# A change to a kernel

A Trainium2 kernel in raw Bass. Each change is traced through the code before it is run; then its result is given, and at the end why.

## The inputs

From the reference program:

~~~python
D_MODEL = 1024
BATCH = 1
SEQ = 512
DEPTH = 2
DEC_BATCH = 8
DEC_SEQ = 8
PAST_LEN = 1024
PAGE_SIZE = 128
HEAD_DIM = 64
POOL_WINDOWS = (2, 4, 8, 16)
POOL_GROUP = D_MODEL // 16
POOL_WIDTH = POOL_GROUP * len(POOL_WINDOWS)
POOL_BUF = max(POOL_WINDOWS) - 1
ATT_WIDTH = 3 * D_MODEL // 8
ATT_HEADS = ATT_WIDTH // HEAD_DIM
DILATED_GROUPS = ((128, 1), (512, 4), (2048, 16))
ATT_BUF = max(w for w, _ in DILATED_GROUPS)
ROPE_DIM = HEAD_DIM // 4
ROPE_THETA = 500000.0
NEG_INF = -1e30
RWKV_WIDTH = 3 * D_MODEL // 8
RWKV_HEADS = RWKV_WIDTH // HEAD_DIM
DECAY_LORA = 64
ICLR_LORA = 64
GATE_LORA = 128
RWKV_PROJ = 3 * RWKV_WIDTH + DECAY_LORA + ICLR_LORA + GATE_LORA
GN_EPS = HEAD_DIM * 1e-5
MIX_WIDTH = POOL_WIDTH + ATT_WIDTH + RWKV_WIDTH
IN_WIDTH = POOL_WIDTH + 3 * ATT_WIDTH + RWKV_PROJ
N_KEYS = 128
N_EXPERTS = N_KEYS * N_KEYS
PEER_HEADS = 8
PEER_TOPK = 16
PEER_QDIM = 256
PEER_BLOCK = 128
RMS_EPS = 1e-6
~~~

The reference program's inputs, by name, type and shape:

~~~text
x_prompt: float32 [1, 512, 1024]
x_sample: float32 [8, 8, 1024]
state_pool: float32 [2, 8, 15, 256]
cache_k: float32 [2, 8, 1024, 6, 64]
cache_v: float32 [2, 8, 1024, 6, 64]
state_shift: float32 [2, 8, 1408]
state_wkv: float32 [2, 8, 6, 64, 64]
norm1_g: float32 [2, 1024]
norm2_g: float32 [2, 1024]
final_g: float32 [1024]
w_in: float32 [2, 1024, 2816]
w_out: float32 [2, 1024, 1024]
pool_w: float32 [2, 4, 64, 64]
pool_scale: float32 [2, 256]
rwkv_mu: float32 [2, 1408]
rwkv_w0: float32 [2, 384]
rwkv_w_up: float32 [2, 64, 384]
rwkv_a0: float32 [2, 384]
rwkv_a_up: float32 [2, 64, 384]
rwkv_g_up: float32 [2, 128, 384]
rwkv_k_k: float32 [2, 384]
rwkv_k_a: float32 [2, 384]
rwkv_r_k: float32 [2, 6, 64]
rwkv_ln_w: float32 [2, 384]
rwkv_ln_b: float32 [2, 384]
peer_wq: float32 [2, 1024, 2048]
peer_subkeys: float32 [2, 8, 2, 128, 128]
peer_u: float32 [2, 16384, 1024]
peer_v: float32 [2, 16384, 1024]
~~~

## The kernel

This version passes the check below. Parts that the changes do not touch are left out, as marked.

~~~python
from contextlib import ExitStack, contextmanager
from collections import namedtuple
import numpy as np
import concourse.bass as bass
from concourse import mybir
# ... lines 6 to 11 stand in the diff
P = 128
LAYERS = 2
D = 1024
KD = D // P
TP_, TS_ = 512, 64
T = TP_ + TS_
HALF = T // 2
NT = 5
ROWS = [P, P, P, P, TS_]
REQ, STEPS = 8, 8
PAST = 1024
HD = 64
HEADS = 6
PAIRS = HEADS // 2
RMS_EPS = 1e-6
GN_EPS = HD * 1e-5
POOL_BUF = 15
NEG = -1e30
BQ, BK, BV, BR = 2, 5, 8, 11
NB_IN = 22
NB_RW = NB_IN - BR
CH = 32
NCH = TP_ // CH
# ... lines 35 to 40 stand in the diff
NG = NKEY // EG
UNIT = 64
NU = T // UNIT
def _count():
    n = 0
    while True:
        yield n
        n += 1
_serial = _count()
class Parts:
    pass
def sbuf(nc, name, shape, dt):
    return nc.sbuf_tensor(f"{name}_{next(_serial)}", shape, dt)
def psum(nc, name, shape, dt):
    return nc.psum_tensor(f"{name}_{next(_serial)}", shape, dt)
class Steps:
    def __init__(self, eng, sem):
        self.eng, self.sem, self.n = eng, sem, 0
    def link(self, ins):
        ins.then_inc(self.sem, 1)
        self.n += 1
        self.eng.wait_ge(self.sem, self.n)
@contextmanager
def stage(nc, *names):
    with ExitStack() as ctx:
        sems = namedtuple("Semaphores", names)(*(ctx.enter_context(nc.semaphore(f"{n}_{next(_serial)}")) for n in names))
        with nc.Block() as block:
            yield block, sems
        with nc.Block() as tidy:
            @tidy.sync
            def _(sp):
                for sem in sems:
                    sp.sem_clear(sem)
# ... lines 74 to 76 left out
        def _(sp):
            for n, (dst, src) in enumerate(c):
                sp.dma_start(dst, src).then_inc(s.loaded, 16)
            sp.wait_ge(s.loaded, 16 * len(c))
def norm_transpose(nc, m, gain):
    with ExitStack() as ctx:
# ... lines 83 to 89 left out
        with stage(nc, "squares", "eps_added", "rooted", "dve_step", "scaled", "turned", "gained", "hi",
                   "lo") as (block, s):
            @block.scalar
            def _(act):
# ... lines 94 to 101 left out
                for n in range(2 * NT):
                    i, r, k = n // 2, ROWS[n // 2], 4 * (n % 2)
                    act.wait_ge(s.gained, n + 1)
                    nc.scalar.activation(m.x_hi[:, k:k + 4, i * P:i * P + r], xg[:, n % 2, :, 0:r],
                                         ACT.Copy).then_inc(s.hi, 1)
            @block.vector
            def _(dve):
                st = Steps(dve, s.dve_step)
                for i, r in enumerate(ROWS):
                    dve.wait_ge(s.squares, i + 1)
                    nc.vector.tensor_scalar(ssq[0:r, i:i + 1], ssq[0:r, i:i + 1], 1.0 / D, RMS_EPS,
                                            ALU.mult, ALU.add).then_inc(s.eps_added, 1)
# ... lines 114 to 118 left out
                def low(n):
                    i, r, k = n // 2, ROWS[n // 2], 4 * (n % 2)
                    dve.wait_ge(s.hi, n + 1)
                    nc.vector.tensor_tensor(m.x_lo[:, k:k + 4, i * P:i * P + r], xg[:, n % 2, :, 0:r],
                                            m.x_hi[:, k:k + 4, i * P:i * P + r].bitcast(F32), ALU.subtract
                                            ).then_inc(s.lo, 1)
                for n in range(2 * NT):
                    i, r, k = n // 2, ROWS[n // 2], 4 * (n % 2)
                    dve.wait_ge(s.turned, n + 1)
                    if n >= 2:
                        dve.wait_ge(s.lo, n - 1)
                    nc.vector.tensor_tensor(xg[:, n % 2, :, 0:r], ps[:, n % 4, :, 0:r],
                                            gain[:, k:k + 4].unsqueeze(2).to_broadcast([P, 4, r]),
# ... lines 132 to 136 left out
            def _(pe):
                for n in range(2 * NT):
                    i, r = n // 2, ROWS[n // 2]
                    pe.wait_ge(s.scaled, i + 1)
                    if n >= 4:
                        pe.wait_ge(s.gained, n - 3)
                    for q in range(4):
                        k = 4 * (n % 2) + q
                        ins = nc.tensor.transpose(ps[:, n % 4, q, 0:r], xn[0:r, i, k * P:(k + 1) * P],
                                                  m.ident[0:r, 0:r])
                    ins.then_inc(s.turned, 1)
def three_passes(nc, out, w_hi, w_lo, x_hi, x_lo, first, last):
    nc.tensor.matmul(out, w_lo, x_hi, start=first, stop=False)
    nc.tensor.matmul(out, w_hi, x_lo, start=False, stop=False)
    return nc.tensor.matmul(out, w_hi, x_hi, start=False, stop=last)
def project(nc, m, w, blocks, out):
    odd = blocks % 2
    with ExitStack() as ctx:
        wb = ctx.enter_context(sbuf(nc, "proj_w", [P, 2, KD, P], F32))
        w_hi = ctx.enter_context(sbuf(nc, "proj_w_hi", [P, 2, KD, P], F32R))
        w_lo = ctx.enter_context(sbuf(nc, "proj_w_lo", [P, 2, KD, P], F32R))
        ps = ctx.enter_context(psum(nc, "proj_ps", [P, 4, 512], F32))
        with stage(nc, "even_in", "odd_in", "hi", "lo", "made", "copied_lo", "copied_hi") as (block, s):
            landed = (s.even_in, s.odd_in)
            @block.sync
            def _(sp):
                for j in range(2):
                    sp.dma_start(wb[:, j], w[j]).then_inc(landed[j], 16)
                def refill(i, j):
                    sp.wait_ge(s.lo, i * 2 + (j + 1))
                    sp.dma_start(wb[:, j], w[i * 2 + (2 + j)]).then_inc(landed[j], 16)
                with sp.Fori(0, blocks // 2 - 1) as i:
                    for j in range(2):
                        refill(i, j)
                if odd:
                    refill(blocks // 2 - 1, 0)
            @block.tensor
            def _(pe):
                def body(i, first, js=(0, 1)):
                    for j in js:
                        pe.wait_ge(s.lo, i * 2 + (j + 1))
                        for half in range(2):
# ... lines 179 to 184 left out
                            ins.then_inc(s.made, 1)
# ... lines 186 to 191 left out
            def _(act):
                def split(i, j, first=False):
                    act.wait_ge(landed[j], i * 16 + 16)
                    if not first:
                        act.wait_ge(s.made, i * 4 + (2 * j - 2))
                    nc.scalar.activation(w_hi[:, j], wb[:, j], ACT.Copy).then_inc(s.hi, 1)
                def copy(i, j):
                    act.wait_ge(s.made, i * 4 + (2 * j + 1))
                    nc.scalar.activation(out[:, bass.ds(i * 2 + j, 1), 0:HALF],
                                         ps[:, 2 * j:2 * j + 1, 0:HALF], ACT.Copy).then_inc(s.copied_lo, 1)
# ... lines 202 to 214 left out
            def _(dve):
                def split(i, j):
                    dve.wait_ge(s.hi, i * 2 + (j + 1))
                    nc.vector.tensor_tensor(w_lo[:, j], wb[:, j], w_hi[:, j].bitcast(F32),
                                            ALU.subtract).then_inc(s.lo, 1)
                def copy(i, j):
                    dve.wait_ge(s.made, i * 4 + (2 * j + 2))
                    nc.vector.tensor_copy(out[:, bass.ds(i * 2 + j, 1), HALF:T],
                                          ps[:, 2 * j + 1:2 * j + 2, 0:HALF]).then_inc(s.copied_hi, 1)
# ... lines 224 to 235 left out
def rotate(nc, m):
    with ExitStack() as ctx:
# ... lines 238 to 240 left out
        with stage(nc, "swapped", "mixed", "dve_step", "v_turned", "v_copied", "stored") as (block, s):
# ... lines 242 to 259 left out
            def _(dve):
                st = Steps(dve, s.dve_step)
                for b in range(6):
# ... lines 263 to 268 left out
                    nc.vector.tensor_tensor(m.proj[:, BQ + b, :], m.proj[:, BQ + b, :], tmp[:],
                                            ALU.add).then_inc(s.mixed, 1)
                    dve.wait_ge(s.mixed, b + 1)
            @block.scalar
            def _(act):
                for i, r in enumerate(ROWS):
                    act.wait_ge(s.v_turned, i + 1)
                    nc.scalar.activation(m.v_tok[0:r, i, :], vps[0:r, i % 2, 0:PAIRS * P], ACT.Copy).then_inc(s.v_copied, 1)
            @block.sync
            def _(sp):
                sp.wait_ge(s.mixed, 6)
                sp.dma_start(m.dram.out_k[m.l], m.proj[:, BK:BK + PAIRS, :]).then_inc(s.stored, 16)
                sp.dma_start(m.dram.out_v[m.l], m.proj[:, BV:BV + PAIRS, :]).then_inc(s.stored, 16)
                sp.wait_ge(s.stored, 32)
def pool(nc, m):
    WP = POOL_BUF + TP_
    WS = POOL_BUF + STEPS
    with ExitStack() as ctx:
# ... lines 287 to 296 left out
        with stage(nc, "zeroed", "loaded", "dve_step", "differed", "mapped", "filled", "scaled",
# ... lines 298 to 314 left out
            def _(dve):
# ... lines 316 to 326 left out
                for x, sm, tm, wd in ((xp, sp_, tp_, WP), (xs, ss_, ts_, WS)):
                    for a in range(2):
                        for o in range(2):
# ... lines 330 to 334 left out
                            while done < win:
                                lo = 2 * done - 1
# ... lines 337 to 345 left out
                nc.vector.tensor_tensor(diff[:], diff[:], m.proj[:, 0:2, :], ALU.subtract).then_inc(s.differed, 1)
# ... lines 347 to 352 left out
            def _(pe):
                pe.wait_ge(s.differed, 1)
                for n in range(4):
                    a, half = n // 2, n % 2
                    nc.tensor.matmul(ps[:, n, 0:HALF], w[:, a, :], diff[:, a, half * HALF:(half + 1) * HALF],
                                     start=True, stop=True).then_inc(s.mapped, 1)
def attend_prompt(nc, m):
    units = [(qt, h) for qt in range(4) for h in range(HEADS)]
    with ExitStack() as ctx:
# ... lines 362 to 366 left out
        s_ps = ctx.enter_context(psum(nc, "att_sps", [P, 2, TP_], F32))
        t_ps = ctx.enter_context(psum(nc, "att_tps", [P, 2, 4, P], F32))
        o_ps = ctx.enter_context(psum(nc, "att_ops", [P, 2, 512], F32))
        with stage(nc, "counts_in", "scored", "maxed", "expd", "normed", "turned", "turned_in", "valued",
                   "out_in", "dve_step") as (block, s):
            @block.sync
            def _(sp):
                sp.dma_start(lc[:], m.dram.count_prompt).then_inc(s.counts_in, 16)
            @block.tensor
            def _(pe):
                def scores(u):
# ... lines 378 to 382 left out
                    nc.tensor.matmul(s_ps[:, u % 2, 0:n], m.proj[o:o + 64, BQ + c, qt * P:(qt + 1) * P],
                                     m.proj[o:o + 64, BK + c, 0:n], start=True, stop=True).then_inc(s.scored, 1)
# ... lines 385 to 404 left out
            def _(act):
# ... lines 406 to 413 left out
                for u, (qt, h) in enumerate(units):
# ... lines 415 to 419 left out
                    nc.scalar.activation(pt[:, u % 2, 0:qt + 1, :], t_ps[:, u % 2, 0:qt + 1, :],
                                         ACT.Copy).then_inc(s.turned_in, 1)
            @block.vector
            def _(dve):
                st = Steps(dve, s.dve_step)
                dve.wait_ge(s.counts_in, 16)
                def mask_max(u):
                    qt = units[u][0]
                    n = (qt + 1) * P
                    dve.wait_ge(s.scored, u + 1)
# ... lines 430 to 455 left out
def attend_sample(nc, m):
# ... lines 457 to 460 left out
    with ExitStack() as ctx:
# ... lines 462 to 471 left out
        s_ps = ctx.enter_context(psum(nc, "dec_sps", [P, 2, 3, 512], F32))
# ... lines 473 to 477 left out
        with stage(nc, "counts_in", "k_in0", "k_in1", "v_in0", "v_in1", "q_in", "scored", "maxed", "expd", "turned",
# ... lines 479 to 481 left out
            def _(sp):
                def keys(b):
# ... lines 484 to 486 left out
                def values(b):
# ... lines 488 to 602 left out
def rwkv_prepare(nc, m, r):
    rw = m.proj_rw[:]
    halves = [(c, half, slice(half * HALF, (half + 1) * HALF)) for c in range(PAIRS) for half in range(2)]
    with ExitStack() as ctx:
# ... lines 607 to 621 left out
        with stage(nc, "loaded", "shifted", "stored", "dve_step", "act_step", "gates_in", "w_up", "w_read",
# ... lines 623 to 625 left out
            def _(sp):
                for dst, src in ((shift[:], m.dram.state_shift[m.l]), (mu[:], m.dram.rwkv_mu[m.l]), (vec[:], m.dram.rwkv_vec[m.l]),
                                 (wa_up[:], m.dram.rwkv_wa[m.l]), (g_up[:], m.dram.rwkv_g[m.l])):
                    sp.dma_start(dst, src).then_inc(s.loaded, 16)
                sp.wait_ge(s.lasts, 2)
                sp.dma_start(m.dram.p_shift[m.l], last_p[:]).then_inc(s.stored, 16)
                sp.dma_start(m.dram.s_shift[m.l], last_s[:]).then_inc(s.stored, 16)
                sp.wait_ge(s.stored, 32)
# ... lines 634 to 689 left out
            def _(dve):
                st = Steps(dve, s.dve_step)
                def split(x, lo, hi):
# ... lines 693 to 738 left out
def rwkv_tile(nc, m, r, tile, w, masks, chunks):
# ... lines 740 to 746 left out
    with ExitStack() as ctx:
        def sb(name, shape):
            return ctx.enter_context(sbuf(nc, name, shape, F32))
# ... lines 750 to 763 left out
            ux, vx, ox = (sb("rt_" + n, [w, 2, REQ, HD]) for n in ("ux", "vx", "ox"))
# ... lines 765 to 774 left out
        with stage(nc, *names) as (block, s):
            @block.vector
            def _(dve):
# ... lines 778 to 788 left out
                for h in range(HEADS):
# ... lines 790 to 796 left out
                    nc.vector.tensor_tensor(tt[:, h, :], n_m[:, h, 0, :], m.ident[0:w, 0:w],
                                            ALU.add).then_inc(s.gram_in, 1)
                for k in range(levels):
                    for h in range(HEADS):
                        dve.wait_ge(s.folded, HEADS * k + h + 1)
                        nc.vector.tensor_tensor(tt[:, h, :], tt[:, h, :], ps[0:w, h, 2 * w:3 * w],
                                                ALU.add).then_inc(s.added, 1)
# ... lines 804 to 807 left out
                if not sample:
                    for n in range(chunks):
# ... lines 810 to 812 left out
                        nc.vector.tensor_tensor(heads(u), heads(uv),
                                                ps[q, 0:2, 0:PAIRS * HD].rearrange("p a (c i) -> p c a i", c=PAIRS),
                                                ALU.add).then_inc(s.u_in, 1)
# ... lines 816 to 819 left out
                        nc.vector.tensor_tensor(r.state[:], r.state[:],
                                                ps[:, 2, 0:PAIRS * HD].rearrange("p (c i) -> p c i", c=PAIRS),
                                                ALU.add).then_inc(s.st_in, 1)
                        dve.wait_ge(s.st_in, n + 1)
                    dve.wait_ge(s.o_in, chunks)
                else:
                    own = m.own_req[:, :].unsqueeze(2).to_broadcast([w, REQ, HD])
                    def request_u(h):
# ... lines 828 to 835 left out
                        nc.vector.tensor_tensor(vx[:, p], tok[:, 3, h * HD:(h + 1) * HD].unsqueeze(1)
                                                .to_broadcast([w, REQ, HD]), own, ALU.mult).then_inc(s.u_in, 1)
# ... lines 838 to 840 left out
                        nc.vector.tensor_reduce(o[:, h, :], ox[:, p].rearrange("p b i -> p i b"), X,
                                                ALU.add).then_inc(s.o_in, 1)
                    def request_state(h):
# ... lines 844 to 848 left out
                        nc.vector.tensor_tensor(state, state,
                                                ps[q:q + 64, 4 * (h % 2) + 2, :].rearrange("p (b i) -> p b i", b=REQ),
                                                ALU.add).then_inc(s.st_in, 1)
# ... lines 852 to 992 left out
def rwkv_out(nc, m, r, ln):
    NHT = NT * HEADS
    with ExitStack() as ctx:
# ... lines 996 to 1000 left out
        with stage(nc, "stored", "centred", "squared", "varied", "rooted", "normed", "back", "scaled",
                   "dve_step") as (block, s):
            @block.sync
            def _(sp):
                sp.dma_start(m.dram.p_wkv[m.l], r.state[:]).then_inc(s.stored, 16)
                sp.dma_start(m.dram.s_wkv[m.l], r.states[:]).then_inc(s.stored, 16)
                sp.wait_ge(s.stored, 32)
            @block.vector
            def _(dve):
# ... lines 1010 to 1012 left out
                nc.vector.tensor_tensor(o, o, wide(0), ALU.add).then_inc(s.centred, 1)
                dve.wait_ge(s.squared, 1)
                st.link(nc.vector.tensor_reduce(stat[:, 1, :], osq[:], X, ALU.add))
                nc.vector.tensor_scalar(stat[:, 1, :], stat[:, 1, :], 1.0 / HD, GN_EPS, ALU.mult,
                                        ALU.add).then_inc(s.varied, 1)
# ... lines 1018 to 1026 left out
            def _(act):
                act.wait_ge(s.centred, 1)
                nc.scalar.activation(osq[:], o, ACT.Square).then_inc(s.squared, 1)
                act.wait_ge(s.varied, 1)
                nc.scalar.activation(stat[:, 2, :], stat[:, 1, :], ACT.Sqrt).then_inc(s.rooted, 1)
                for c in range(PAIRS):
                    act.wait_ge(s.back, c + 1)
                    for part, t in ((0, slice(0, TP_)), (1, slice(TP_, T))):
                        ins = nc.scalar.activation(m.mixed[:, 5 + c, t], ps[:, c, part, 0:t.stop - t.start],
                                                   ACT.Identity, bias=ln[:, 6, c:c + 1], scale=ln[:, 5, c:c + 1])
                    ins.then_inc(s.scaled, 1)
            @block.tensor
            def _(pe):
                pe.wait_ge(s.normed, 1)
                for c in range(PAIRS):
                    for i, rows in enumerate(ROWS):
                        ins = nc.tensor.transpose(ps[:, c, i // 4, (i % 4) * P:(i % 4) * P + rows],
                                                  r.o[0:rows, i, c * P:(c + 1) * P], m.ident[0:rows, 0:rows])
                    ins.then_inc(s.back, 1)
def rwkv(nc, m):
    with ExitStack() as ctx:
        def sb(name, shape):
            return ctx.enter_context(sbuf(nc, name, shape, F32))
# ... lines 1050 to 1061 left out
            def _(sp):
                sp.dma_start(r.states[:], m.dram.state_wkv[m.l]).then_inc(s.loaded, 16)
                sp.dma_start(ln[:], m.dram.rwkv_vec[m.l]).then_inc(s.loaded, 16)
                sp.wait_ge(s.loaded, 32)
            @block.vector
            def _(dve):
                nc.vector.memset(r.state[:], 0.0)
                nc.vector.memset(r.o[TS_:P, NT - 1, :], 0.0)
        with nc.Fori(0, TP_ // P) as i:
# ... lines 1071 to 1073 left out
def mix_out(nc, m):
    with ExitStack() as ctx:
        w = ctx.enter_context(sbuf(nc, "out_w", [P, KD, D], F32))
        w_hi = ctx.enter_context(sbuf(nc, "out_w_hi", [P, KD, D], F32R))
        w_lo = ctx.enter_context(sbuf(nc, "out_w_lo", [P, KD, D], F32R))
        x_hi = ctx.enter_context(sbuf(nc, "out_x_hi", [P, KD, T], F32R))
        x_lo = ctx.enter_context(sbuf(nc, "out_x_lo", [P, KD, T], F32R))
        ps = ctx.enter_context(psum(nc, "out_ps", [P, 8, 512], F32))
        with stage(nc, "loaded0", "loaded1", "hi", "lo", "made", "added") as (block, s):
            loaded = (s.loaded0, s.loaded1)
            @block.sync
            def _(sp):
                for n in range(2):
                    q = slice(4 * n, 4 * n + 4)
                    sp.dma_start(w[:, q], m.dram.w_out[m.l, :, q]).then_inc(loaded[n], 16)
            @block.scalar
            def _(act):
                for k in range(KD):
                    nc.scalar.activation(x_hi[:, k], m.mixed[:, k], ACT.Copy)
                    act.wait_ge(loaded[k // 4], 16)
                    nc.scalar.activation(w_hi[:, k], w[:, k], ACT.Copy).then_inc(s.hi, 1)
            @block.tensor
            def _(pe):
                def products(n, k):
                    i, half, rows = n // 2, n % 2, ROWS[n // 2]
                    t, c = slice(i * P, i * P + rows), slice(half * 512, (half + 1) * 512)
                    return three_passes(nc, ps[0:rows, n % 8, :], x_hi[:, k, t], x_lo[:, k, t],
                                        w_hi[:, k, c], w_lo[:, k, c], k == 0, k == KD - 1)
                for k in range(KD):
                    pe.wait_ge(s.lo, k + 1)
                    for n in range(8):
                        ins = products(n, k)
                        if k == KD - 1:
                            ins.then_inc(s.made, 1)
                for n in range(8, 2 * NT):
                    pe.wait_ge(s.added, n - 7)
                    for k in range(KD):
                        ins = products(n, k)
                    ins.then_inc(s.made, 1)
            @block.vector
            def _(dve):
                for k in range(KD):
                    dve.wait_ge(s.hi, k + 1)
                    nc.vector.tensor_tensor(x_lo[:, k], m.mixed[:, k], x_hi[:, k].bitcast(F32), ALU.subtract)
                    nc.vector.tensor_tensor(w_lo[:, k], w[:, k], w_hi[:, k].bitcast(F32),
                                            ALU.subtract).then_inc(s.lo, 1)
                for n in range(2 * NT):
                    i, half, rows = n // 2, n % 2, ROWS[n // 2]
# ... lines 1122 to 1174 stand in the diff
        for u in range(n):
# ... lines 1176 to 1183 stand in the diff
        for u in range(n):
# ... lines 1185 to 1253 stand in the diff
                return tps[:, :, :] if i % 2 == 0 else r.q_ps[:, 0, 0:3 * P].rearrange("p (n c) -> p n c", n=3)
            @block.scalar
            def _(act):
                act.wait_ge(s.centred, 1)
                nc.scalar.activation(score, score, ACT.Exp).then_inc(s.expd, 1)
                for i in range(NT):
                    act.wait_ge(s.turned, i + 1)
                    for n, dst in enumerate((i1T, i2T, gT)):
                        ins = nc.scalar.activation(dst[:, i * P:(i + 1) * P], bank(i)[:, n, :], ACT.Copy)
                    ins.then_inc(s.turned_in, 1)
            @block.vector
            def _(dve):
                st = Steps(dve, s.dve_step)
                L = st.link
                L(nc.vector.tensor_copy(gs[:, 0, :].unsqueeze(2), score[:, :, 0:1]))
                nc.vector.tensor_tensor(score, score, gs[:, 0, :].unsqueeze(2).to_broadcast([P, NT * PH, TOPK]),
                                        ALU.subtract).then_inc(s.centred, 1)
                dve.wait_ge(s.expd, 1)
                L(nc.vector.tensor_reduce(gs[:, 0, :], score, X, ALU.add))
                L(nc.vector.reciprocal(gs[:, 1, :], gs[:, 0, :]))
                nc.vector.tensor_tensor(score, score, gs[:, 1, :].unsqueeze(2).to_broadcast([P, NT * PH, TOPK]),
                                        ALU.mult).then_inc(s.outs, 1)
            @block.tensor
            def _(pe):
                pe.wait_ge(s.outs, 1)
                for i in range(NT):
                    if i >= 2:
                        pe.wait_ge(s.turned_in, i - 1)
                    for n in range(3):
                        ins = nc.tensor.transpose(bank(i)[:, n, :], r.out[:, n, i].rearrange("p h k -> p (h k)"),
                                                  m.ident[:])
                    ins.then_inc(s.turned, 1)
def gates(nc, m, i1T, i2T, gT):
# ... lines 1287 to 1289 left out
    with ExitStack() as ctx:
# ... lines 1291 to 1296 left out
        names = ["hot", "act_hot", "act_step", "slots_free", "made", "banks_free", "moved", "unit_free0", "unit_free1", "unit_free2"]
        with stage(nc, *names) as (block, s):
            unit_free = (s.unit_free0, s.unit_free1, s.unit_free2)
            @block.vector
            def _(dve):
                with dve.Fori(0, T // (4 * TB)) as n:
                    for b in range(4):
                        dve.wait_ge(s.slots_free, n * 4 + (b + 1))
                        nc.vector.tensor_tensor(a2[:, b], m.iota[:].unsqueeze(1).to_broadcast([P, TB, P]),
                                                i2T[:, bass.ds(n * (4 * TB) + b * TB, TB)].unsqueeze(2)
                                                .to_broadcast([P, TB, P]), ALU.is_equal)
                        for j in range(ACT_TB, TB):
                            t = bass.ds(n * (4 * TB) + (b * TB + j), 1)
                            ins = nc.vector.tensor_scalar(a1[:, b, j, :], m.iota[:], i1T[:, t], gT[:, t],
                                                          ALU.is_equal, ALU.mult)
                        ins.then_inc(s.hot, 1)
            @block.tensor
            def _(pe):
                pe.sem_inc(s.slots_free, 3)
                with pe.Fori(0, T // (4 * TB)) as n:
                    for b in range(4):
                        pe.wait_ge(s.hot, n * 4 + (b + 1))
# ... lines 1319 to 1323 left out
                        ins.then_inc(s.made, 1)
                        pe.wait_ge(s.made, n * 4 + b)
                        pe.sem_inc(s.slots_free, 1)
            @block.scalar
            def _(act):
                def hot(batch, slot, first=False):
# ... lines 1330 to 1332 left out
                    for j in range(ACT_TB):
                        nc.scalar.activation(dist[:, j, :], m.iota[:], ACT.Abs,
                                             bias=i1T[:, bass.ds(batch * TB + j, 1)], scale=-1.0
                                             ).then_inc(s.act_step, 1)
                    for j in range(ACT_TB):
                        t = bass.ds(batch * TB + j, 1)
                        act.wait_ge(s.act_step, batch * ACT_TB + (j + 2))
                        ins = nc.scalar.activation(a1[:, slot, j, :], dist[:, j, :], ACT.Relu, bias=gT[:, t],
# ... lines 1341 to 1345 left out
                nc.scalar.activation(ngT[:], gT[:], ACT.Copy, scale=-1.0).then_inc(s.act_step, 1)
                act.wait_ge(s.act_step, 1)
                hot(0, 0, True)
                with act.Fori(0, NU // BUFS) as n:
                    for k in range(BUFS):
                        act.wait_ge(unit_free[k], n * 16 + 16)
                        with act.Fori(0, NB // 4) as q:
                            for b in range(4):
                                hot(n * (BUFS * NB) + q * 4 + (k * NB + b + 1), (b + 1) % 4)
                                act.wait_ge(s.made, n * (BUFS * NB) + q * 4 + (k * NB + b + 1))
                                nc.scalar.activation(
                                    gst[:, k, :, bass.ds(q * (4 * TB) + b * TB, TB)].rearrange("p i t -> p t i"),
                                    ps[:, b], ACT.Copy).then_inc(s.banks_free, 1)
# ... lines 1359 to 1361 left out
            def _(sp):
                with sp.Fori(0, NU // BUFS) as n:
                    for k in range(BUFS):
                        sp.wait_ge(s.moved, n * BUFS + (k + 1))
                        sp.dma_start(m.dram.gate_dram[n * BUFS + k].rearrange("g p c -> p g c"),
                                     gst[:, k].rearrange("p (g e) t -> p g (e t)", e=EG)
                                     ).then_inc(unit_free[k], 16)
                for k in range(BUFS):
                    sp.wait_ge(unit_free[k], 16 * (NU // BUFS) + 16)
def experts(nc, m):
    with ExitStack() as ctx:
        def sb(name, shape, dt=F32):
            return ctx.enter_context(sbuf(nc, name, shape, dt))
# ... lines 1375 to 1384 left out
        with stage(nc, *names) as (block, s):
# ... lines 1386 to 1408 left out
            def _(pe):
# ... lines 1410 to 1421 left out
                def second_product(g, j, first=False):
                    pe.wait_ge(s.al, g * EG + EG)
                    pe.wait_ge(s.vl, g + 1)
                    for n in range(KD):
                        if not (first and n < 2):
                            pe.wait_ge(s.added, g * KD + (n - 1))
# ... lines 1428 to 1444 left out
            def _(act):
                def split_u(g, j, turn, first=False):
                    act.wait_ge(u_in[j], turn * 16 + 16)
                    if not first:
                        act.wait_ge(s.h_made, g * EG - EG)
                    nc.scalar.activation(u_hi[:, j], u_raw[:, j], ACT.Copy).then_inc(s.uh, 1)
                def step(g, j, turn, first=False, last=False):
                    if not last:
                        split_u(g + 1, 1 - j, turn + j, first and j == 0)
                    act.wait_ge(v_in[j], turn * 16 + 16)
                    if not first:
                        act.wait_ge(s.out_made, g * KD - KD)
                    nc.scalar.activation(v_hi[:, j], v_raw[:, j], ACT.Copy).then_inc(s.vh, 1)
                    for e in range(EG):
# ... lines 1459 to 1461 left out
                        nc.scalar.activation(a_raw[:, e, :].rearrange("p (a t) -> p a t", a=2),
                                             hp[:, e, :, 0:HALF], ACT.Gelu).then_inc(s.gelud, 1)
                        act.wait_ge(s.gated, g * EG + (e + 1))
                        nc.scalar.activation(a_hi[:, j, e, :], a_raw[:, e, :], ACT.Copy).then_inc(s.ah, 1)
# ... lines 1466 to 1474 left out
            def _(dve):
                def split_u(g, j):
                    dve.wait_ge(s.uh, g + 1)
                    nc.vector.tensor_tensor(u_lo[:, j], u_raw[:, j], u_hi[:, j].bitcast(F32),
                                            ALU.subtract).then_inc(s.ul, 1)
                def split_v(g, j):
                    dve.wait_ge(s.vh, g + 1)
                    nc.vector.tensor_tensor(v_lo[:, j], v_raw[:, j], v_hi[:, j].bitcast(F32),
                                            ALU.subtract).then_inc(s.vl, 1)
                def add(g, ns):
                    for n in ns:
                        dve.wait_ge(s.out_made, g * KD + (n + 1))
                        a = acc[:, n, :].rearrange("p (a t) -> p a t", a=2)
                        nc.vector.tensor_tensor(a, a, op[:, n % 2, :, 0:HALF], ALU.add).then_inc(s.added, 1)
                def step(g, j, turn, first=False, last=False):
                    if not last:
                        split_u(g + 1, 1 - j)
                    dve.wait_ge(g_in[j], turn * 16 + 16)
                    for e in range(EG):
# ... lines 1494 to 1501 left out
                        nc.vector.tensor_tensor(a_lo[:, j, e, :], a_raw[:, e, :], a_hi[:, j, e, :].bitcast(F32),
                                                ALU.subtract).then_inc(s.al, 1)
# ... lines 1504 to 1517 left out
        with stage(nc, "turned", "added") as (block, s):
            @block.tensor
            def _(pe):
                for n in range(2 * NT):
                    i, rows = n // 2, ROWS[n // 2]
                    if n >= 4:
                        pe.wait_ge(s.added, n - 3)
                    for q in range(4):
                        ins = nc.tensor.transpose(ps[0:rows, n % 4, q * P:(q + 1) * P],
                                                  acc[:, 4 * (n % 2) + q, i * P:i * P + rows], m.ident[:])
                    ins.then_inc(s.turned, 1)
            @block.vector
            def _(dve):
                for n in range(2 * NT):
                    i, rows = n // 2, ROWS[n // 2]
                    dve.wait_ge(s.turned, n + 1)
                    hh = m.h[0:rows, i, (n % 2) * 512:(n % 2 + 1) * 512]
                    nc.vector.tensor_tensor(hh, hh, ps[0:rows, n % 4, :], ALU.add).then_inc(s.added, 1)
def final_norm(nc, m):
    with ExitStack() as ctx:
# ... lines 1538 to 1541 left out
        with stage(nc, "loaded", "squares", "eps_added", "rooted", "dve_step", "done", "stored") as (block, s):
            @block.sync
            def _(sp):
                sp.dma_start(g[:], m.dram.final_g).then_inc(s.loaded, 16)
                for i, r in enumerate(ROWS):
                    sp.wait_ge(s.done, i + 1)
                    sp.dma_start(m.dram.y[i * P:i * P + r, :], y[0:r, i, :]).then_inc(s.stored, 16)
                sp.wait_ge(s.stored, 16 * NT)
            @block.scalar
            def _(act):
                for i, r in enumerate(ROWS):
                    nc.scalar.activation(junk[0:r, :], m.h[0:r, i, :], ACT.Square,
                                         accum_out=st_[0:r, 0, i:i + 1]).then_inc(s.squares, 1)
                    act.wait_ge(s.squares, i + 1)
                for i, r in enumerate(ROWS):
                    act.wait_ge(s.eps_added, i + 1)
                    nc.scalar.activation(st_[0:r, 1, i:i + 1], st_[0:r, 0, i:i + 1], ACT.Sqrt).then_inc(s.rooted, 1)
            @block.vector
            def _(dve):
                st = Steps(dve, s.dve_step)
                dve.wait_ge(s.loaded, 16)
                for i, r in enumerate(ROWS):
                    dve.wait_ge(s.squares, i + 1)
                    nc.vector.tensor_scalar(st_[0:r, 0, i:i + 1], st_[0:r, 0, i:i + 1], 1.0 / D, RMS_EPS,
                                            ALU.mult, ALU.add).then_inc(s.eps_added, 1)
# ... lines 1567 to 1573 left out
    m.dram = namedtuple("Dram", sorted(d))(*(d[n] for n in sorted(d)))
    with ExitStack() as ctx:
        def sb(name, shape):
            return ctx.enter_context(sbuf(nc, name, shape, F32))
        m.h = sb("h", [P, NT, D])
        m.ident, m.iota = sb("ident", [P, P]), sb("iota", [P, P])
# ... lines 1580 to 1582 left out
            def _(sp):
                loads = [(m.h[:, 0:4, :], m.dram.x_prompt), (m.h[0:TS_, 4, :], m.dram.x_sample),
                         (m.ident[:], m.dram.c_ident), (m.iota[:], m.dram.c_iota)]
                for dst, src in loads:
                    sp.dma_start(dst, src).then_inc(s.loaded, 16)
                sp.wait_ge(s.loaded, 16 * len(loads))
# ... lines 1589 to 1658 left out
    half = HD // 8
# ... lines 1660 to 1687 left out
def _layouts(i):
    i = {k: np.asarray(v) for k, v in i.items()}
    L = LAYERS
# ... lines 1691 to 1735 left out
def _returned(o):
    L = LAYERS
# ... lines 1738 to 1758 left out
~~~

## The check

Each version is built for the chip and then run in the instruction-level simulator with its race detector on. The run must end, and the outputs must be finite and agree with the reference within bounds. A version can fail by a data race, a semaphore race, a deadlock, NaN or inf, wrong values, a read of memory that it has not written, or a refusal by the build. The simulator fills memory that was never written with NaN and refuses most reads of bytes that still belong to an earlier tile. The race detector takes semaphore waits and drains, with what follows from them, as order. Queue order serves between TensorE's matmuls and transposes, except in the row-tile case below; on another engine it does not order a compute instruction's write after an earlier compute instruction's read, whatever the distance. It also counts as data races, when nothing orders them, two engines on one PSUM bank and 32-partition quadrant, reads included; two matmuls from different row tiles of one tiling mode into one bank and quadrant; and two Pool instructions in which different Q7 cores both read or both write the same 16 partitions, the cores being counted from each operand's start partition. A wait on an engine's compute instruction covers its earlier compute instructions. Most reads of SBUF or PSUM bytes last written under another tensor's name are refused, padding included.

## Change 1, to the kernel above

~~~diff
--- before.py
+++ after.py
@@ -6,6 +6,7 @@
 F32 = mybir.dt.float32
 F32R = mybir.dt.float32r
 U32 = mybir.dt.uint32
+BF16 = mybir.dt.bfloat16
 ALU = mybir.AluOpType
 ACT = mybir.ActivationFunctionType
 X = mybir.AxisListType.X
@@ -35,6 +36,8 @@
 DECAY = float(np.exp(-0.5))
 PH, TOPK = 8, 16
 NKEY = 128
+CANDIDATES = [(0, 1, 16), (1, 4, 8), (4, 8, 4), (8, 16, 1)]
+NCAND = sum((hi - lo) * width for lo, hi, width in CANDIDATES)
 NB_Q = 16
 TPAD = NT * P
 EG = 2
@@ -1122,53 +1125,8 @@
                     dve.wait_ge(s.made, n + 1)
                     hh = m.h[0:rows, i, half * 512:(half + 1) * 512]
                     nc.vector.tensor_tensor(hh, hh, ps[0:rows, n % 8, :], ALU.add).then_inc(s.added, 1)
-def query_scores(nc, m, block, s, l, h, r, par):
-    @block.sync
-    def _(sp):
-        sp.dma_start(r.w[:], m.dram.peer_wq[l, bass.ds(h * 2, 2)].rearrange("b p k c -> p b k c")
-                     ).then_inc(s.w_in, 16)
-        sp.dma_start(r.keys[:], m.dram.peer_keys[l, h]).then_inc(s.keys_in, 16)
-    @block.scalar
-    def _(act):
-        act.wait_ge(s.w_in, 16)
-        for j in range(2):
-            nc.scalar.activation(r.w_hi[:, j], r.w[:, j], ACT.Copy).then_inc(s.w_hi, 1)
-        for n in range(4):
-            act.wait_ge(s.made, n + 1)
-            nc.scalar.activation(r.q[:, n // 2, (n % 2) * HALF:(n % 2 + 1) * HALF], r.q_ps[:, n, 0:HALF],
-                                 ACT.Copy).then_inc(s.q_in, 1)
-        for n in range(3):
-            c = slice(4 * n, min(4 * n + 4, 2 * NT))
-            act.wait_ge(s.scored, n + 1)
-            nc.scalar.activation(r.sc[par][:, c, :], r.s_ps[:, c, :], ACT.Copy)
-    @block.tensor
-    def _(pe):
-        for j in range(2):
-            pe.wait_ge(s.w_lo, j + 1)
-            for half in range(2):
-                t = slice(half * HALF, (half + 1) * HALF)
-                for k in range(KD):
-                    ins = three_passes(nc, r.q_ps[:, 2 * j + half, 0:HALF], r.w_hi[:, j, k, :], r.w_lo[:, j, k, :],
-                                       m.x_hi[:, k, t], m.x_lo[:, k, t], k == 0, k == KD - 1)
-                ins.then_inc(s.made, 1)
-        pe.wait_ge(s.q_in, 4)
-        pe.wait_ge(s.keys_in, 16)
-        for n in range(2 * NT):
-            i, a = n // 2, n % 2
-            ins = nc.tensor.matmul(r.s_ps[:, n, :], r.q[:, a, i * P:(i + 1) * P], r.keys[:, a, :],
-                                   start=True, stop=True)
-            if n % 4 == 3 or n == 2 * NT - 1:
-                ins.then_inc(s.scored, 1)
-    def split_low(dve):
-        for j in range(2):
-            dve.wait_ge(s.w_hi, j + 1)
-            nc.vector.tensor_tensor(r.w_lo[:, j], r.w[:, j], r.w_hi[:, j].bitcast(F32),
-                                    ALU.subtract).then_inc(s.w_lo, 1)
-    return split_low
-def top_keys(nc, m, dve, s, r, h, par, between):
-    st = Steps(dve, s.dve_step)
-    L = st.link
-    def top16(n, values, spare, best, where, between=None):
+def top_keys(nc, L, r, h, par):
+    def top16(n, values, spare, best, where):
         for u in range(n):
             ins = nc.vector.max(best(u)[:, 0:8], values(u))
         L(ins)
@@ -1176,8 +1134,6 @@
             nc.vector.max_index(where(u)[:, 0:8], best(u)[:, 0:8], values(u))
             ins = nc.vector.match_replace(spare(u), best(u)[:, 0:8], values(u), -3.0e38)
         L(ins)
-        if between is not None:
-            between(dve)
         for u in range(n):
             ins = nc.vector.max(best(u)[:, 8:16], spare(u))
         L(ins)
@@ -1185,69 +1141,156 @@
             ins = nc.vector.max_index(where(u)[:, 8:16], best(u)[:, 8:16], spare(u))
         L(ins)
     top16(2 * NT, lambda u: r.sc[par][:, u, :], lambda u: r.spare[:, u, :],
-          lambda u: r.top[:, u // 2, u % 2, :], lambda u: r.idx[:, u // 2, u % 2, :], between)
-    nc.vector.tensor_copy(r.idxf[:], r.idx[:])
-    L(nc.vector.tensor_tensor(r.cand[:].rearrange("p i (a b) -> p i a b", a=TOPK),
-                              r.top[:, :, 0, :].unsqueeze(3).to_broadcast([P, NT, TOPK, TOPK]),
-                              r.top[:, :, 1, :].unsqueeze(2).to_broadcast([P, NT, TOPK, TOPK]), ALU.add))
+          lambda u: r.top[:, u // 2, u % 2, :], lambda u: r.idx[:, u // 2, u % 2, :])
+    nc.vector.tensor_copy(r.idxf[par][:], r.idx[:])
+    at = 0
+    for lo, hi, width in CANDIDATES:
+        n = (hi - lo) * width
+        ins = nc.vector.tensor_tensor(
+            r.cand[:, :, at:at + n].rearrange("p i (a b) -> p i a b", b=width),
+            r.top[:, :, 0, lo:hi].unsqueeze(3).to_broadcast([P, NT, hi - lo, width]),
+            r.top[:, :, 1, 0:width].unsqueeze(2).to_broadcast([P, NT, hi - lo, width]), ALU.add)
+        at += n
+    L(ins)
     top16(NT, lambda u: r.cand[:, u, :], lambda u: r.cand2[:, u, :],
-          lambda u: r.best[:, u, :], lambda u: r.place[:, u, :])
+          lambda u: r.best[:, u, :], lambda u: r.place[par][:, u, :])
     nc.vector.tensor_copy(r.out[:, 2, :, bass.ds(h, 1), :], r.best[:].unsqueeze(2))
-    nc.vector.tensor_scalar(r.slot[:, 0], r.place[:], 4, None, ALU.logical_shift_right)
-    L(nc.vector.tensor_scalar(r.slot[:, 1], r.place[:], TOPK - 1, None, ALU.bitwise_and))
-    L(nc.vector.tensor_copy(r.slotf[:], r.slot[:]))
-    for a in range(2):
-        ins = nc.vector.tensor_tensor(r.eq[:, a].rearrange("p i k n -> p (i k) n"),
-                                      r.slotf[:, a].rearrange("p i k -> p (i k)").unsqueeze(2)
-                                      .to_broadcast([P, NT * TOPK, TOPK]),
-                                      m.iota[:, 0:TOPK].unsqueeze(1).to_broadcast([P, NT * TOPK, TOPK]),
-                                      ALU.is_equal)
-    L(ins)
-    for a in range(2):
-        ins = nc.vector.tensor_tensor(r.eq[:, a], r.eq[:, a],
-                                      r.idxf[:, :, a, :].unsqueeze(2).to_broadcast([P, NT, TOPK, TOPK]), ALU.mult)
-    L(ins)
-    for a in range(2):
-        nc.vector.tensor_reduce(r.out[:, a, :, bass.ds(h, 1), :], r.eq[:, a], X, ALU.add)
+def find_slots(nc, L, r, par):
+    place = r.place[par][:].rearrange("p i k -> p (i k)")
+    pf, a, start, start2 = (r.dec[:, n, :] for n in range(4))
+    nc.vector.tensor_scalar(r.shifted[:, 0], place, 3, None, ALU.logical_shift_right)
+    nc.vector.tensor_scalar(r.shifted[:, 1], place, 2, None, ALU.logical_shift_right)
+    L(nc.vector.tensor_copy(pf, place))
+    L(nc.vector.tensor_copy(r.shiftedf[:], r.shifted[:]))
+    L(nc.vector.tensor_scalar(a, r.shiftedf[:, 0], 1.0, 0.0, ALU.subtract, ALU.max))
+    L(nc.vector.scalar_tensor_tensor(out=a, in0=r.shiftedf[:, 1], scalar=-6.0, in1=a, op0=ALU.add, op1=ALU.max))
+    L(nc.vector.scalar_tensor_tensor(out=a, in0=pf, scalar=-48.0, in1=a, op0=ALU.add, op1=ALU.max))
+    nc.vector.tensor_copy(r.slot[:, 0], a)
+    nc.vector.tensor_scalar(start, a, 8.0, 8.0, ALU.mult, ALU.add)
+    L(nc.vector.tensor_scalar(start2, a, 4.0, 24.0, ALU.mult, ALU.add))
+    nc.vector.scalar_tensor_tensor(out=start, in0=a, scalar=16.0, in1=start, op0=ALU.mult, op1=ALU.min)
+    L(nc.vector.scalar_tensor_tensor(out=start2, in0=a, scalar=48.0, in1=start2, op0=ALU.add, op1=ALU.min))
+    L(nc.vector.tensor_tensor(start, start, start2, ALU.min))
+    L(nc.vector.tensor_tensor(r.slot[:, 1], pf, start, ALU.subtract))
+    for n in range(2):
+        ins = nc.vector.tensor_tensor(r.eq[:, n], r.slot[:, n].unsqueeze(1).to_broadcast([P, TOPK, NT * TOPK]),
+                                      r.slots[:], ALU.is_equal)
+    return ins
 def route(nc, m, i1T, i2T, gT):
     with ExitStack() as ctx:
         def sb(name, shape, dt=F32):
             return ctx.enter_context(sbuf(nc, name, shape, dt))
         r = Parts()
-        r.w, r.w_hi, r.w_lo = (sb("rt_w" + n, [P, 2, KD, P], dt) for n, dt in (("", F32), ("h", F32R), ("l", F32R)))
+        r.w = sb("rt_w", [P, 2, KD, P])
+        r.w_hi, r.w_lo = ([sb("rt_w" + n, [P, 2, KD, P], F32R) for _ in range(2)] for n in "hl")
         r.keys = sb("rt_keys", [P, 2, NKEY])
         r.q = sb("rt_q", [P, 2, TPAD])
         r.sc = [sb("rt_sc", [P, 2 * NT, NKEY]) for _ in range(2)]
         r.spare = sb("rt_spare", [P, 2 * NT, NKEY])
         r.top = sb("rt_top", [P, NT, 2, TOPK])
-        r.idx, r.idxf = sb("rt_idx", [P, NT, 2, TOPK], U32), sb("rt_idxf", [P, NT, 2, TOPK])
-        r.cand, r.cand2 = sb("rt_cand", [P, NT, TOPK * TOPK]), sb("rt_cand2", [P, NT, TOPK * TOPK])
-        r.best, r.place = sb("rt_best", [P, NT, TOPK]), sb("rt_place", [P, NT, TOPK], U32)
-        r.slot, r.slotf = sb("rt_slot", [P, 2, NT, TOPK], U32), sb("rt_slotf", [P, 2, NT, TOPK])
-        r.eq = sb("rt_eq", [P, 2, NT, TOPK, TOPK])
+        r.idx = sb("rt_idx", [P, NT, 2, TOPK], U32)
+        r.idxf = [sb("rt_idxf", [P, NT, 2, TOPK], BF16) for _ in range(2)]
+        r.cand, r.cand2 = sb("rt_cand", [P, NT, NCAND]), sb("rt_cand2", [P, NT, NCAND])
+        r.best = sb("rt_best", [P, NT, TOPK])
+        r.place = [sb("rt_place", [P, NT, TOPK], U32) for _ in range(2)]
+        r.shifted, r.shiftedf = sb("rt_shift", [P, 2, NT * TOPK], U32), sb("rt_shiftf", [P, 2, NT * TOPK])
+        r.dec = sb("rt_dec", [P, 4, NT * TOPK])
+        r.slot = sb("rt_slot", [P, 2, NT * TOPK], BF16)
+        r.slots = sb("rt_slots", [P, TOPK, NT * TOPK], BF16)
+        r.eq, r.picked = (sb("rt_" + n, [P, 2, TOPK, NT * TOPK], BF16) for n in ("eq", "picked"))
         r.out = sb("rt_out", [P, 3, NT, PH, TOPK])
         gs = sb("rt_gs", [P, 2, NT * PH])
         r.q_ps = ctx.enter_context(psum(nc, "rt_qps", [P, 4, 512], F32))
         r.s_ps = ctx.enter_context(psum(nc, "rt_sps", [P, 12, NKEY], F32))
         tps = ctx.enter_context(psum(nc, "rt_tps", [P, 3, P], F32))
-        names = ["w_in", "keys_in", "w_hi", "w_lo", "made", "q_in", "scored", "dve_step"]
-        def turn(find, make, par):
+        names = ["w_in", "keys_in", "w_hi", "made", "q_in", "scored", "hot", "picked", "dve_step"]
+        def turn(find, par, make=None, split=None, look=None):
             with stage(nc, *names) as (block, s):
-                if make is not None:
-                    split_low = query_scores(nc, m, block, s, m.l, make, r, 1 - par)
+                @block.sync
+                def _(sp):
+                    if make is not None:
+                        sp.dma_start(r.keys[:], m.dram.peer_keys[m.l, make]).then_inc(s.keys_in, 16)
+                    if split is not None:
+                        sp.dma_start(r.w[:], m.dram.peer_wq[m.l, bass.ds(split * 2, 2)]
+                                     .rearrange("b p k c -> p b k c")).then_inc(s.w_in, 16)
+                @block.tensor
+                def _(pe):
+                    if make is None:
+                        return
+                    w_hi, w_lo = r.w_hi[1 - par], r.w_lo[1 - par]
+                    for j in range(2):
+                        for half in range(2):
+                            t = slice(half * HALF, (half + 1) * HALF)
+                            for k in range(KD):
+                                ins = three_passes(nc, r.q_ps[:, 2 * j + half, 0:HALF], w_hi[:, j, k, :],
+                                                   w_lo[:, j, k, :], m.x_hi[:, k, t], m.x_lo[:, k, t],
+                                                   k == 0, k == KD - 1)
+                            ins.then_inc(s.made, 1)
+                    pe.wait_ge(s.keys_in, 16)
+                    pe.wait_ge(s.q_in, 4)
+                    for n in range(2 * NT):
+                        i, a = n // 2, n % 2
+                        ins = nc.tensor.matmul(r.s_ps[:, n, :], r.q[:, a, i * P:(i + 1) * P], r.keys[:, a, :],
+                                               start=True, stop=True)
+                        if n % 4 == 3 or n == 2 * NT - 1:
+                            ins.then_inc(s.scored, 1)
+                @block.scalar
+                def _(act):
+                    if split is not None:
+                        act.wait_ge(s.w_in, 16)
+                        for j in range(2):
+                            nc.scalar.activation(r.w_hi[par][:, j], r.w[:, j], ACT.Copy).then_inc(s.w_hi, 1)
+                    if make is not None:
+                        for n in range(4):
+                            act.wait_ge(s.made, n + 1)
+                            nc.scalar.activation(r.q[:, n // 2, (n % 2) * HALF:(n % 2 + 1) * HALF],
+                                                 r.q_ps[:, n, 0:HALF], ACT.Copy).then_inc(s.q_in, 1)
+                        for n in range(3):
+                            c = slice(4 * n, min(4 * n + 4, 2 * NT))
+                            act.wait_ge(s.scored, n + 1)
+                            nc.scalar.activation(r.sc[1 - par][:, c, :], r.s_ps[:, c, :], ACT.Copy)
+                @block.gpsimd
+                def _(pool):
+                    if look is not None:
+                        for a in range(2):
+                            pool.wait_ge(s.hot, 1)
+                            nc.gpsimd.tensor_tensor(
+                                r.picked[:, a].rearrange("p n (i k) -> p n i k", k=TOPK),
+                                r.eq[:, a].rearrange("p n (i k) -> p n i k", k=TOPK),
+                                r.idxf[1 - par][:, :, a, :].rearrange("p i n -> p n i").unsqueeze(3)
+                                .to_broadcast([P, TOPK, NT, TOPK]), ALU.mult).then_inc(s.picked, 1)
+                    if split is not None:
+                        for j in range(2):
+                            pool.wait_ge(s.w_hi, j + 1)
+                            nc.gpsimd.tensor_tensor(r.w_lo[par][:, j], r.w[:, j], r.w_hi[par][:, j].bitcast(F32),
+                                                    ALU.subtract)
                 @block.vector
                 def _(dve):
-                    if find is None:
+                    L = Steps(dve, s.dve_step).link
+                    if look is not None:
+                        find_slots(nc, L, r, 1 - par).then_inc(s.hot, 1)
+                    if find is not None:
+                        top_keys(nc, L, r, find, par)
+                    elif look is None and make is None:
                         nc.vector.memset(r.q[:, :, T:TPAD], 0.0)
-                        split_low(dve)
-                    else:
-                        top_keys(nc, m, dve, s, r, find, par, None if make is None else split_low)
-        turn(None, 0, 1)
-        with nc.Fori(0, PH // 2 - 1) as i:
-            turn(i * 2, i * 2 + 1, 0)
-            turn(i * 2 + 1, i * 2 + 2, 1)
-        turn(PH - 2, PH - 1, 0)
-        turn(PH - 1, None, 1)
+                        nc.vector.tensor_copy(r.slots[:], m.iota[:, 0:TOPK].unsqueeze(2)
+                                              .to_broadcast([P, TOPK, NT * TOPK]))
+                    if look is not None:
+                        for a in range(2):
+                            dve.wait_ge(s.picked, a + 1)
+                            nc.vector.tensor_reduce(r.out[:, a, :, bass.ds(look, 1), :],
+                                                    r.picked[:, a].rearrange("p n (i k) -> p i k n", k=TOPK),
+                                                    X, ALU.add)
+        turn(None, 0, split=0)
+        turn(None, 1, make=0, split=1)
+        turn(0, 0, make=1, split=2)
+        with nc.Fori(0, (PH - 3) // 2) as i:
+            turn(i * 2 + 1, 1, make=i * 2 + 2, split=i * 2 + 3, look=i * 2)
+            turn(i * 2 + 2, 0, make=i * 2 + 3, split=i * 2 + 4, look=i * 2 + 1)
+        turn(PH - 3, 1, make=PH - 2, split=PH - 1, look=PH - 4)
+        turn(PH - 2, 0, make=PH - 1, look=PH - 3)
+        turn(PH - 1, 1, look=PH - 2)
+        turn(None, 0, look=PH - 1)
         with stage(nc, "dve_step", "centred", "expd", "outs", "turned", "turned_in") as (block, s):
             score = r.out[:, 2].rearrange("p i h k -> p (i h) k")
             def bank(i):
~~~

### Trace

1. Hunks in order.
   - Constants: `BF16`, `CANDIDATES` and `NCAND` are added.
   - `query_scores` is removed. Its DMA, ACT and PE parts move into `turn`, and the `w_lo` subtraction moves from DVE to Pool.
   - `top_keys` loses `between`, fills `cand` in four pieces, and writes `idxf[par]` and `place[par]`.
   - `find_slots` is new: it decodes places into two slots and makes `eq`.
   - `route` doubles `w_hi`, `w_lo`, `idxf` and `place`, and adds `shifted`, `shiftedf`, `dec`, `slots` and `picked`. Several of these are bf16.
   - `turn` becomes a pipeline of split, make, find and look. Semaphores `hot` and `picked` are added, `w_lo` is dropped.
   - The calls to `turn` are rescheduled.

2. Candidate list. `NCAND` = 1·16 + 3·8 + 4·4 + 8·1 = 64. Does it hold every possible top-16 sum? With both lists sorted, pair (a,b) is dominated by (a+1)(b+1)−1 others, so (a+1)(b+1) ≤ 16 is needed. That gives b ≤ 15 at a=0, 7 at a=1, 4 at a=2, 3 at a=3, 2 at a=4, 1 at a=5..7 and 0 at a=8..15. Widths 16, 8, 4, 1 cover all of it. The row-major order is kept.

3. Writes of `cand`. `at` runs 0, 16, 40, 56, ending at 64. The shapes are [P,5,1,16], [P,5,3,8], [P,5,4,4] and [P,5,8,1], and both broadcast operands match each. `L(ins)` waits on the fourth add; a wait on a compute instruction covers the engine's earlier compute instructions, so all four precede `max`. The `r.top` reads follow the last `L` of the first `top16`.

4. Decode of a: max(0, (place>>3)−1, (place>>2)−6, place−48).
   - place 0: 0. 15: max(0,0,−3) = 0. 16: 1. 35: max(3,2) = 3. 39: 3.
   - 40: max(4,4) = 4. 48: max(5,6,0) = 6. 55: max(5,7,7) = 7.
   - 56: max(6,8,8) = 8. 60: max(6,9,12) = 12. 63: 15.

   Group starts should be 0, 8a+8, 4a+24 and 48+a. The code takes min(16a, 8a+8, 4a+24, a+48): a=0 → 0; 1 → 16; 3 → 32; 4 → 40; 7 → 52; 8 → 56; 15 → 63. Then `slot[:, 1]` = place − start is the right b at each end.

5. Order inside `find_slots`. The two shifts precede `L(... pf ...)`, which covers them before `shiftedf` is copied. Each update of `a` is linked. `slot[:, 0]` and `start` are unlinked, but the linked `start2` after them covers them before `start` is updated in place. The second `start` update is covered by the linked `start2` min. Nothing overwrites `a` after its readers, so there is no write after an unordered read. The `eq` compares follow the link on `slot[:, 1]`.

6. Number formats. Could bf16 alter an index? Key indices reach 127 and slots 15; 8 significand bits hold both exactly. `eq` is 0 or 1, a product is 0 or an index, and the sum has one nonzero term and goes to fp32 `r.out`. `place` reaches 63 and shifts stay U32 to U32 as before. Low-precision accumulation is absent.

7. The lookup layout. `eq[:, n]` is [P,16,80] with slot number outermost, against `slots[p,n,:] = n` from `iota[:, 0:TOPK]`. Pool multiplies it as [P,16,5,16] by `idxf[1 - par][:, :, a, :]` turned to p n i and broadcast over k: three free dims, strides 1, 32, 0. The reduce views `picked` as p i k n and sums n, giving [5,16] into `r.out[:, a, :, look, :]`, the same output form as the removed reduce.

8. Pipeline by turns.
   - T0 (par 0): split 0 into `w_hi[0]`, `w_lo[0]`; DVE writes the `q` tail and `slots`.
   - T1 (par 1): make 0 reads `w_hi[0]`, fills `sc[0]`; split 1 fills `w_hi[1]`.
   - T2 (par 0): find 0 reads `sc[0]`, writes `place[0]`, `idxf[0]`; make 1 reads `w_hi[1]`, fills `sc[1]`; split 2 fills `w_hi[0]`.
   - Loop, (8−3)//2 = 2 trips. i=0: find 1 with par 1, look 0 from `place[0]`, make 2, split 3; then find 2 with par 0, look 1. i=1: finds 3, 4, makes 4, 5, splits 5, 6, looks 2, 3.
   - Tail: find 5 (par 1), make 6, split 7, look 4; find 6 (par 0), make 7, look 5; find 7 (par 1), look 6; look 7 with par 0 from `place[1]`.

   Every head is split, made, found and looked up once, at the right parity. No head is read before it is written.

9. Removed waits: `pe.wait_ge(s.w_lo, j + 1)`. Who now orders Pool's `w_lo` before PE? The consumer is in the next `stage`, past the end of `nc.Block` and the `tidy` Block. Neither final Pool write has an increment, so this leans on the block's end. The replaced code leaned on it likewise for the unincremented `r.sc[par]` ACT copies, consumed by DVE a turn later; those copies show that block ends order unincremented work, for ACT at least. The Block body is not printed, so for Pool this rests on its all-engine meaning.

10. Concurrent accesses in one turn. PE reads `w_hi[1-par]` while ACT and Pool write index `par`. ACT fills `sc[1-par]` while DVE reads `sc[par]`. Pool reads `idxf[1-par]` while DVE writes `idxf[par]`; `find_slots` reads `place[1-par]`. `r.w` is read by ACT after `w_in` 16 and by Pool after `w_hi`. DVE's `r.out[:, 2]` copy and the reduces into rows 0 and 1 are disjoint. None overlap.

11. Pool against itself. All its operands start at partition 0 and cover 128 partitions, so each Q7 core keeps its own 16. The four instructions write disjoint bytes and none reads another's output. Pool touches only SBUF here, respecting the Trainium skill's page on PSUM, by which GpSimd cannot access PSUM.

12. Semaphore traces. `hot`: one increment after the second `eq`, both Pool waits at 1. `picked`: Pool increments 1, 2; DVE waits 1, 2 after `top_keys`. Could `picked` ≥ 1 be met by the second multiply? The Trainium skill's GPSIMD reference says completion needs all eight cores, and each core takes its second share after its first, so the first completes no later. `dve_step` uses one `Steps` object for both helpers, so its count runs on. `w_hi` 1, 2; `made` 1..4; `q_in` 4; `scored` 1..3.

13. Deadlock? PE's four products await nothing in the turn. ACT awaits `w_in`, then `made`. Pool awaits `hot`, then `w_hi`; DVE awaits `picked`, which needs only `hot`, issued first. No cycle appears.

14. PSUM: `q_ps` 4 banks, `s_ps` 3, `tps` 1, unchanged. ACT reads `q_ps` bank n after `made` n+1, while PE writes another; `s_ps` group n is one bank, read after `scored` n+1 and not rewritten in that turn.

15. Space. Weights grow 16384 bytes, `cand` shrinks 7680, `idxf` is level, `place` +320, slot work +1600, `slots` +2560; `eq` plus `picked` equals the old `eq`. Net about +13 KiB, to roughly 92 KB for route's own buffers. `mix_out` alone holds 98304 + 36864 bytes of its own beside `h`, so route is not obviously the peak; the full total cannot be formed from the printed lines.

16. Operand legality. Pool `subtract` writes an F32R tile from F32 operands, formerly on DVE. The Trainium skill does not say whether Pool may produce F32R, so a builder refusal cannot be excluded but no printed line shows one. `scalar_tensor_tensor` has two SBUF inputs at start partition 0, same quadrant. Empty engine bodies (PE returning early) issue nothing.

17. Padding rows: `q` columns 576 to 639 are zeroed in T0, before T1's matmuls. Ties there can give odd places, which at worst match no slot and give 0, still finite, and every `r.out` element is written.

18. Weighing. Decode, parity, waits and buffers all close. The riskiest new access is Pool's `w_lo[par]` write read by PE a turn later; it closes by the end of `with nc.Block() as block` in `stage`. The residual doubt is a builder rule on Pool's F32R output. The forecast is that the version passes.

Verdict before the run: it passes the check (chance of passing: 84 in 100).

### Result

The version passed the check.

## Why change 1 passed

A near version failed with a data race:

~~~text
RaceCondition: Single-core race (core 0)
READ(rt_q_320) without proper synchronization with prior op WRITE(rt_q_320) which is DVE instruction #900, but this READ is only synchronized with DVE instructions through #899.
Prior Instruction I-5371 : DVE Memset out=[dt.float32@rt_q_320_set+576:[[1280, 128], [640, 2], [1, 64]]] mode=Const constant=0 
Current Instruction I-5342 :  PE Matmult out=[dt.float32@rt_sps_343_set+1024:[[1536, 128], [1, 128]]] in=[dt.float32@rt_keys_319_set:[[256, 128], [1, 128]], dt.float32@rt_q_320_set+512:[[1280, 128], [1, 128]]] start_tensor_calc=True stop_tensor_calc=True tile_size=(128, 128) tile_position=(0, 0) 
~~~

From that version to this one:

~~~diff
--- before.py
+++ after.py
@@ -1272,5 +1272,5 @@
                     if find is not None:
                         top_keys(nc, L, r, find, par)
-                    elif look is None:
+                    elif look is None and make is None:
                         nc.vector.memset(r.q[:, :, T:TPAD], 0.0)
                         nc.vector.tensor_copy(r.slots[:], m.iota[:, 0:TOPK].unsqueeze(2)
~~~

The tail of `r.q` could most easily have broken. The matmul at i = 4 reads columns 512 to 639, and `nc.vector.memset(r.q[:, :, T:TPAD], 0.0)` writes 576 to 639.

In the old kernel both stood in one turn, made safe by `split_low`: it ran on DVE after the memset and incremented `w_lo`, which PE awaited. By the stated check rule, a wait on an engine's compute instruction covers its earlier compute instructions. Change 1 moves that subtraction to Pool and drops the wait, so with no other wait on DVE put in for PE, the memset has to lie in an earlier turn, one without matmuls. `elif look is None and make is None:` admits only `turn(None, 0, split=0)`; PE there returns at once, and the matmuls follow in a later stage.

The near version's `elif look is None:` also admits `turn(None, 1, make=0, split=1)`. Its message pairs the memset at `rt_q_320_set+576` (DVE #900) with the matmul reading `+512`, synchronized only through #899; this is likely the second turn's memset. `made`, `q_in` and `keys_in` carry no DVE progress.

The rewritten bytes are zeros that T0 already stored, so wrong values on the chip are not shown (not run).

The trace in hindsight. Steps 8 and 17 decided it: they put the tail write in T0, "before T1's matmuls". Neither quoted `make is None`, the condition that keeps it there. Step 9 listed the removed `w_lo` wait for Pool's product alone, though that wait had also ordered the memset before PE.

Recounted sound: `NCAND` 64, the decode, and net growth of 13184 bytes. Step 9 rested on the unprinted Block body and step 16 on an unknown builder rule; the pass settles both for this build and simulator, not for the chip. It also settles step 15's space total for the build.

To carry over. When work moves to another engine and its semaphore wait is dropped, list every earlier instruction on the old engine that the wait also covered, and check in which turns each still runs beside its reader.
